# A change to a kernel

A Trainium2 kernel in raw Bass. Each change is traced through the code before it is run; then its result is given, and at the end why.

## The inputs

From the reference program:

~~~python
D_MODEL = 1024
BATCH = 1
SEQ = 1024
DEPTH = 1
MIX_WIDTH = D_MODEL
SB_HEADS = 8
SB_HEAD_DIM = 64
SB_WIDTH = SB_HEADS * SB_HEAD_DIM
SB_SCALE = SB_HEAD_DIM ** -0.5
MLA_HEADS = 4
QK_NOPE = 128
QK_ROPE = 64
V_DIM = 128
Q_LORA = 256
KV_LORA = 128
MLA_WIDTH = MLA_HEADS * V_DIM
MLA_SCALE = (QK_NOPE + QK_ROPE) ** -0.5
ROPE_BASE = 10000.0
IN_COLS = 3 * SB_WIDTH + Q_LORA + KV_LORA + QK_ROPE
D_FF = 4 * D_MODEL
BLOCK_Q = 128
NORM_EPS = 1e-6
_first_inputs = first_inputs
_narrow_inputs = first_inputs
MEM_LEN = 256
BRANCH_WIDTH = 512
N_BRANCHES = 5
GDN_HEADS = 4
GDN_HEAD_DIM = 128
GDN_CONV = 4
GDN_CHUNK = 64
CONF_WIDTH = 31
SWA_Q_HEADS = 8
SWA_KV_HEADS = 2
SWA_HEAD_DIM = 64
WINDOW = 128
REL_BUCKETS = 32
REL_MAX_DIST = 128
LRU_BLOCKS = 8
LRU_BLOCK_W = BRANCH_WIDTH // LRU_BLOCKS
LRU_CONV = 4
LRU_C = 8.0
XATTN_HEADS = 4
XATTN_HEAD_DIM = BRANCH_WIDTH // XATTN_HEADS
IN_COLS_2 = sum(SPLIT_SIZES)
_first_inputs_2 = second_inputs
def setup_inputs(seed=0):
    out = dict(first_inputs(seed))
    for name, value in second_inputs(seed + 1).items():
        if name != "x":
            out[name + "_2"] = value
    return out
def setup_inputs(seed=0):
    import zlib
    import numpy as np
    out = dict(_drawn_inputs(seed))
    spreads = {}
    factors = {'g_pre_2': 3.256,
     'g_post_2': 6.338,
     'b_in_2': 7.649,
     'a_log_2': 3.627,
     'a_dt_bias_2': 2.75,
     'a_norm_g_2': 26.596,
     'b_dw_b_2': 2.77,
     'b_ln_g_2': 29.917,
     'b_ln_b_2': 32.864,
     'c_sinks_2': 200.0,
     'rel_bias_2': 200.0,
     'd_conv_b_2': 62.376,
     'd_w_a_2': 64.0,
     'd_b_a_2': 64.0,
     'd_w_x_2': 64.0,
     'd_b_x_2': 42.896,
     'd_lambda_2': 56.408,
     'g_mem_2': 4.809,
     'd_conv_w_2': 8.0}
    for name, (base, spread) in spreads.items():
        noise = np.random.default_rng([zlib.crc32(name.encode()), seed]).standard_normal(out[name].shape)
        drawn = base * np.exp(spread * noise) if base else spread * noise
        out[name] = __import__('jax').numpy.asarray(drawn.astype(out[name].dtype))
    for name, factor in factors.items():
        out[name] = (out[name] * factor).astype(out[name].dtype)
    return out
~~~

## The kernel

This version passes the check below. Parts that the changes do not touch are left out, as marked.

~~~python
from collections import namedtuple
from contextlib import ExitStack, contextmanager
from math import pi
import numpy as np
import concourse.bass as bass
from concourse import mybir
F32 = mybir.dt.float32
I32 = mybir.dt.int32
F32R = mybir.dt.float32r
ALU = mybir.AluOpType
ACT = mybir.ActivationFunctionType
AX = mybir.AxisListType
P = 128
S = 1024
NB = S // P
D = 1024
DC = D // P
HALF = 512
QUARTER = S // 4
F_FF = 4 * D
SB_H, SB_D = 8, 64
MLA_H, NOPE, ROPE = 4, 128, 64
MLA_SCALE = float((NOPE + ROPE) ** -0.5)
Q_LORA, KV_LORA = 256, 128
MEM = 256
BW = 512
# ... lines 27 to 32 left out
C_ID = 0
C_ONE = C_ID + P
# ... lines 35 to 40 left out
C_SGN = C_FREQ + 1
C_EPS = C_SGN + 1
# ... lines 43 to 85 left out
A_SPLIT = A_RES + DC * S
A_WORK = A_SPLIT + 2 * DC * S
A_Y = A_WORK + 6 * S
A_T = A_Y + 2 * DC * S
A_END = 52800
class Split:
    def __init__(self, hi, lo):
        self.hi, self.lo = hi, lo
    def __getitem__(self, key):
        return Split(self.hi[key], self.lo[key])
class Mem:
    def __init__(self, nc):
        self.nc = nc
        self.base = nc.sbuf_base + (-nc.sbuf_base) % 32
        self.ps = nc.alloc_psum_tensor("psum", [P, 8, HALF], F32)[:, :, :]
        self.const = self.at("const", A_CONST, F32, C_W)
        self.par = self.at("par", A_PAR, F32, PAR_W)
        self.res = self.at("res", A_RES, F32, DC, S)
# ... lines 104 to 107 left out
        self.top, self.end = A_SPLIT, A_END
        self.split = self.take_split("normed", DC, S)
        self.raw = self.at("raw", A_WORK, F32, 2, S)
        self.weights = Split(self.at("w_hi", A_WORK + 2 * S, F32R, 2, S), self.at("w_lo", A_WORK + 4 * S, F32R, 2, S))
# ... lines 112 to 115 left out
    def c(self, at, w=P):
        return self.const[:, at:at + w]
    def p(self, name, k=0, w=1):
        at = PAR[name][0] + k
        return self.par[:, at:at + w]
    def clear(self, top=A_SPLIT, end=A_END):
        self.top, self.end = top, end
    def take(self, *shape):
        self.top += -self.top % 8
        v = self.at("buffer", self.top, F32, *shape)
        self.top += int(np.prod(shape))
        assert self.top <= self.end, self.top
        return v
# ... lines 129 to 145 left out
    pe.matmul(out, w.hi, x.hi, start=first, stop=False)
    pe.matmul(out, w.hi, x.lo, start=False, stop=False)
    return pe.matmul(out, w.lo, x.hi, start=False, stop=last)
def halves(v):
    return [v[:, h * HALF:(h + 1) * HALF] for h in range(2)]
class Pace:
    def __init__(self, *points):
        self.points = points
    def __call__(self, n):
        for (n0, t0), (n1, t1) in zip(self.points, self.points[1:]):
            if n <= n1:
                return t0 + (n - n0) * (t1 - t0) / (n1 - n0)
        return t1 + (n - n1) * (t1 - t0) / (n1 - n0)
SB_LIM = 30.0
def woven(*lanes):
    due = [[next(lane), n, lane] for n, lane in enumerate(lanes)]
    while due:
        turn = min(due, key=lambda entry: (entry[0], entry[1]))
        at = next(turn[2], None)
        if at is None:
            due.remove(turn)
        else:
            turn[0] = at
# ... lines 169 to 191 left out
FRONT = [("q", 0), ("k", 0), ("v", 0), ("q", 1), ("k", 1), ("v", 1), ("low", 0), ("low", 1), ("low", 2), ("low", 3),
         ("q", 2), ("k", 2), ("v", 2), ("q", 3), ("k", 3), ("v", 3)]
FRONT_TILES = [{"q": 0, "k": 4, "v": 8, "low": 12}[kind] + j for kind, j in FRONT]
BRANCHES = (0, 3, 2, 4, 1)
# ... lines 196 to 201 left out
class Feed:
    def __init__(self):
        self.slots, self.units = [], []
        self.passes("o", 0)
        for part in range(FF_PARTS):
# ... lines 207 to 221 left out
        self.done_at = {u.slot: n + 1 for n, u in enumerate(self.units)}
# ... lines 223 to 235 left out
    def adds(self, n):
        return n - self.ups(n)
def first_block(nc, m, d):
    ff = Feed()
# ... lines 240 to 242 left out
    N_FRONT = len(slots)
    slots += ff.slots
    first = [(0, 0), (1, 0), (0, 1), (1, 1)]
    units = first + [(j, h) for j in range(2, N_IN1) for h in range(2)]
    N = 32
# ... lines 248 to 251 left out
    m.clear(top=A_RES, end=A_SPLIT)
    x = m.res
    low, res = m.take(5, S), m.take(3, S)
    qr = m.at("q_rope", A_RES, F32, 4, S)
    vm = m.at("v_latent", A_RES + 4 * S, F32, NB, BW)
    xn = m.split
    m.clear(top=A_SPLIT, end=A_WORK)
# ... lines 259 to 261 left out
    mo_last = m.take(S)
    pr_even, pt_even = m.at("probs_even", A_WORK + 2 * S, F32, S), m.at("turned_even", A_WORK + 4 * S, F32, S)
    prs, pts = (pr_even, pr), (pt_even, pt)
    kn_parts = m.at("k_low", normed_at, F32, 2, S), m.at("k_high", normed_at + 3 * S, F32, 2, S)
    kv_parts = m.at("o_a", normed_at + 2 * S, F32, S), m.at("o_b", normed_at + 5 * S, F32, S)
# ... lines 267 to 273 stand in the diff
    m.clear(top=A_Y, end=A_T)
# ... lines 275 to 280 stand in the diff
    T = MLA_H * NB
    rows_order = list(range(NB))
    def row_of(t):
        return rows_order[t // MLA_H]
    small = m.take(3, T)
# ... lines 286 to 292 left out
    lsq = [res[:, 0], res[:, 1]]
    lroot = res[:, 2]
    z_ps = [m.ps[:, 2 * s:2 * s + 2, :] for s in range(2)]
    o_ps = m.ps[:, 4]
    gp = [m.ps[:, 5], m.ps[:, 6]]
# ... lines 298 to 305 stand in the diff
    step_at = [gemm_at + N * gemm_pace + 3.0]
# ... lines 307 to 313 stand in the diff
    OUT = [("sb", 0), ("sb", 1), ("mla", 0), ("mla", 1)]
    def out_ps(n):
        return m.ps[:, 7] if n == 3 else o_ps
    def scores(t):
        if row_of(t) < HALF // P:
# ... lines 319 to 335 left out
    first_z = ff.index("z", HALF_TILES[0], 0)
    z_half = m.at("z_half", A_Y, F32, DC, S)
# ... lines 338 to 344 stand in the diff
        return ff.adds(ff.index(kind, tile, half) + 1)
    def hidden_by(tile, half):
        return ff.ups(ff.index("up", tile, half) + 1)
    def sum_of(n):
# ... lines 349 to 355 stand in the diff
               "lat_summed", "lat_logged", "lat_rooted", "lat_scaled", "lat_hi", "lat_lo", "k_turned", "k_rope",
               "product_done", "kept", "q_turned", "q_rope", "s_first", "s_done", "max_done", "negated", "p_ready", "inverted",
# ... lines 358 to 360 left out
               "mlp_logged", "mlp_rooted", "mlp_scaled", "mlp_hi", "mlp_even", "mlp_odd", "gains_ready", "fin_squared",
# ... lines 362 to 368 stand in the diff
            q_rope, s_first, s_done, max_done, negated, p_ready, inverted, diagonal, t_done, t_low, t_high, l_done, l_copied,
# ... lines 370 to 374 left out
        staged, landed, stored = (staged_a, staged_b), (weights_a, weights_b), (stored_a, stored_b, stored_c)
        x_in, r_in = (x_a, x_b, x_c, x_d, x_e, x_f), (r_a, r_b, r_c, r_d)
# ... lines 377 to 382 left out
        def slot_due(n):
            if n - 2 < N_IN1:
                return pace(max(unit_at(n - 2, 0), unit_at(n - 2, 1)) + 1)
            if n - 2 < N_FRONT:
                return gemm_at + gemm_pace * {0: 8, 1: 16, 2: 32}[n - 2 - N_IN1]
            return stream(ff.done_at[n - 2 - N_FRONT])
        held = [j for j, (kind, _) in enumerate(FRONT) if kind != "low" or j == FRONT.index(("low", 3))]
        def turn(j):
            return held.index(j)
        def stores_before(r):
            return sum(t % 3 == r % 3 and FRONT[j][0] in "qk" for t, j in enumerate(held[:r]))
        @block.sync
# ... lines 395 to 408 stand in the diff
                    sp.dma_start(pos_i[32 * part:32 * part + 32].bitcast(I32),
                                 d["positions"][:, part * QUARTER:(part + 1) * QUARTER].partition_broadcast(32)).then_inc(pos_in, 16)
                yield 60.0
                sp.wait_ge(signed, 1)
# ... lines 413 to 416 left out
                yield step_at[T] + 60.0
                sp.wait_ge(l_done, T)
                sp.dma_start(m.const[:, C_LVL:C_W], d["consts"][:, C_LVL:C_W]).then_inc(levels_in, 16)
# ... lines 420 to 426 stand in the diff
                    if kind == "in1":
                        sp.dma_start(to, d["w_in1"][j]).then_inc(landed[n % 2], 16)
                    elif kind == "qn":
                        sp.dma_start(to, d["w_qn"]).then_inc(landed[n % 2], 16)
                    elif kind == "qr":
                        sp.dma_start(to, d["w_qr"]).then_inc(landed[n % 2], 16)
# ... lines 433 to 441 left out
            def stick():
                for i in range(SB_H // 2):
# ... lines 444 to 450 left out
                    to = staged[i % 2]
# ... lines 452 to 459 left out
            def latent():
                j = FRONT.index(("low", 3))
                yield pace(unit_at(j, 1) + 1) + 3.0
                sp.wait_ge(unit_kept, unit_at(j, 1) + 1)
                for part in range(2):
                    for half in range(2):
                        sp.dma_start(low[64 * half:64 * half + 64, 3 + part], res[64 * part:64 * part + 64, turn(j) % 3]).then_inc(kr_in, 16)
                yield T_LOW
                sp.wait_ge(unit_done, len(units))
                sp.wait_ge(tables_out, 128)
                sp.dma_start(tab, d["rope"].rearrange("a p t -> p a t")).then_inc(tab_in, 16)
# ... lines 471 to 484 left out
            def spill():
                for h in range(2):
                    cut = slice(h * HALF, (h + 1) * HALF)
                    for part in range(4):
                        yield d_end[h] + 14.0 + calm[h] * (DC + 1.2 * part)
# ... lines 490 to 516 stand in the diff
                        yield pace(n + kk / DC)
                        if kk == 0:
                            pe.wait_ge(w_lo, j + 1)
# ... lines 520 to 529 stand in the diff
                        pe.matmul(gp[n % 2], hi, xh, start=kk == 0, stop=False)
                        pe.matmul(gp[n % 2], hi, xl, start=False, stop=False)
                        mm = pe.matmul(gp[n % 2], lo, xh, start=False, stop=kk == DC - 1)
                    mm.then_inc(unit_done, 1)
            def values():
# ... lines 535 to 547 left out
            def stick():
                for u in range(U + 2):
                    if u < U:
                        yield plan.time(u, 0.0)
                        scores_of(u)
                    if 1 <= u <= U:
                        yield plan.time(u, 0.05)
                        sums_of(u - 1)
                    if u >= 2:
                        yield plan.time(u, 0.1)
                        values_of(u - 2)
# ... lines 559 to 596 left out
            def latent():
# ... lines 598 to 664 left out
            def scores_of_step(t):
# ... lines 666 to 679 left out
                rows, to = slice(64 * (h % 2), 64 * (h % 2) + 64), scores(t)
# ... lines 681 to 689 left out
            def outputs():
                for n in range(4):
                    yield t_out[n] + (3.5 if n < 3 else 9.0)
                    pe.wait_ge(out_added, 3 * n + 3)
                    if n == 0:
                        pe.wait_ge(o_kept, 2 * SB_H // 2)
                    if n >= 1:
                        pe.wait_ge(out_logged, n)
                    pe.matmul(out_ps(n), m.c(C_ONE), osum, start=True, stop=True).then_inc(out_summed, 1)
# ... lines 699 to 765 left out
        def _(act):
            act.preload_act_table_set(LN_EXP)
            def tables():
                yield 56.0
                act.wait_ge(reduced, 17)
                for j in range(2):
                    act.activation(table[:, j], red[:, j], ACT.Sin).then_inc(sines, 1)
                act.preload_act_table_set(LN_EXP)
# ... lines 774 to 801 stand in the diff
                    act.wait_ge(*slot_free(n))
                if n == N_FRONT + 1:
                    act.wait_ge(t_done, T - 1)
# ... lines 805 to 834 stand in the diff
                for i in range(SB_H // 2):
                    j = FRONT.index(("v", i))
                    for h in range(2):
                        yield pace(unit_at(j, h) + 1) + 3.5
                        act.wait_ge(v_turned, 2 * i + h + 1)
                        if i >= 1:
                            act.wait_ge(v_out, 16 * i)
                        else:
                            act.wait_ge(signed, 1)
                        act.activation(halves(vt)[h], l_ps, ACT.Copy).then_inc(v_kept, 1)
            def stick():
                for u in range(U + 1):
                    if u >= 1:
                        w = u - 1
                        c0 = plan.rounds[w][3]
                        yield plan.time(u, 0.15)
# ... lines 851 to 862 left out
            def latent():
# ... lines 864 to 892 left out
                for n in range(N):
# ... lines 894 to 901 left out
                    if kind == "qn":
                        to = halves(qn[:, j])[h]
                    elif kind == "qr":
                        to = halves(qr[:, j])[h]
                    elif kind == "kn":
                        to = halves(kn(j))[h]
                    else:
                        to = vm[:, j]
                    act.activation(to, m.ps[:, 5 + n % 3], ACT.Copy).then_inc(kept, 1)
                for t in range(T + 1):
# ... lines 912 to 919 left out
                    if t < T:
# ... lines 921 to 927 left out
                        act.activation(prs[t % 2][:, 0:n], scores(t)[:, 0:n], ACT.Exp, bias=nm[:, t:t + 1],
                                       scale=MLA_SCALE, accum_out=rs[:, t:t + 1]).then_inc(p_ready, 1)
            def outputs():
# ... lines 931 to 954 left out
            def hidden_units():
# ... lines 956 to 967 left out
            def z_halves():
                for i, j in enumerate(HALF_TILES):
                    n = first_z + i
                    yield stream(n + 1) + 0.2
                    act.wait_ge(feed_done, n + 1)
                    act.activation(halves(z_half[:, i])[0], m.ps[:, n % RING], ACT.Identity, bias=m.p("b_in", j)).then_inc(z_kept, 1)
            def mlp_sums():
                for h in range(2):
                    for j in range(DC):
                        yield stream(h * DC + j + 1) + 1.0
                        n = h * DC + j
                        act.wait_ge(joined, added_by("o", j, h))
                        if n >= 2:
                            act.wait_ge(mlp_added, sum_of(n - 2))
                        act.activation(squares[:, j % 2], halves(resid[:, j])[h], ACT.Square).then_inc(mlp_squared, 1)
            def mlp_roots():
                for h in range(2):
                    yield o_end[h] + 3.4
                    act.wait_ge(mlp_summed, h + 1)
                    act.activation(sums[h], n_ps, ACT.Ln, bias=m.c(C_EPS, 1), scale=1.0 / D).then_inc(mlp_logged, 1)
# ... lines 988 to 994 stand in the diff
                for h in range(2):
# ... lines 996 to 1005 left out
            def last_roots():
                for h in range(2):
# ... lines 1008 to 1018 left out
                    act.activation(root, root, ACT.Exp, scale=-0.5).then_inc(fin_rooted, 1)
                    yield d_end[h] + 7.8
                    act.wait_ge(pre_sum, h + 1)
                    act.activation(both_roots, both_roots, ACT.Ln, bias=m.c(C_EPS, 1), scale=1.0 / D).then_inc(pre_logged, 1)
                    act.wait_ge(pre_logged, h + 1)
                    act.activation(both_roots, both_roots, ACT.Exp, scale=-0.5).then_inc(pre_rooted, 1)
                    for j in range(DC):
# ... lines 1026 to 1044 stand in the diff
                    if n == N_FRONT + 1:
                        pool.wait_ge(l_done, T - 1)
                    pool.tensor_tensor(ws.lo[:, n % 2], raw[:, n % 2], ws.hi[:, n % 2].bitcast(F32), ALU.subtract).then_inc(w_lo, 1)
            def stick():
# ... lines 1049 to 1065 left out
            def outputs():
                for n, (kind, half) in enumerate(OUT):
                    source = so if kind == "sb" else mo
                    for j in range(4):
                        yield t_out[n] + 9.5 + 1.3 * j
                        to = 4 * (kind == "mla") + j
                        pool.wait_ge(out_hi, 4 * n + j + 1)
                        if n == 2 and j == 0:
                            pool.wait_ge(out_lo, 2 * 4)
                        pool.tensor_tensor(halves(ao.lo[:, to])[half], halves(source[j])[half], halves(ao.hi[:, to])[half].bitcast(F32),
                                           ALU.subtract).then_inc(out_lo, 1)
# ... lines 1077 to 1083 stand in the diff
                for h in range(2):
                    for j in range(1, DC, 2):
                        yield d_end[h] + 11.5 + calm[h] * j
# ... lines 1087 to 1093 stand in the diff
                count = 0
                def step(ins):
# ... lines 1096 to 1106 left out
                for j, shift in enumerate((0.25, 0.0)):
# ... lines 1108 to 1115 left out
                    if j == 0:
                        step(dve.tensor_scalar(red[:, j], red[:, j], pi / 2, None, ALU.add))
                    step(dve.tensor_scalar(red[:, j], red[:, j], lim, -lim, ALU.min, ALU.max))
                yield 57.0
                dve.wait_ge(sines, 2)
# ... lines 1121 to 1151 stand in the diff
                    part, z = soft[:, u % 3, :, c0:HALF], z_ps[u % 2][:, :, c0:HALF]
                    yield plan.time(u, 0.1)
                    dve.wait_ge(z_done, u + 1)
                    if u >= 3:
                        dve.wait_ge(arg_ready, u - 2)
                        dve.wait_ge(sum_ready, plan.sums(u - 3))
# ... lines 1158 to 1164 left out
                yield plan.time(U + 1, 0.25)
                keep(U - 1)
            def keep(u):
                i, g, kb, c0 = plan.rounds[u]
# ... lines 1169 to 1174 stand in the diff
                dve.wait_ge(lat_squared, 2)
                dve.tensor_tensor(lroot, lsq[0], lsq[1], ALU.add).then_inc(lat_added, 1)
                yield T_LOW + 7.0
                dve.wait_ge(tab_in, 16)
                dve.wait_ge(kr_in, 64)
                dve.tensor_tensor(kr, low[:, 3], tab[:, 0], ALU.mult).then_inc(k_turned, 1)
                dve.tensor_tensor(low[:, 4], low[:, 4], tab[:, 1], ALU.mult).then_inc(k_turned, 1)
# ... lines 1182 to 1206 left out
                for t in range(T + 2):
# ... lines 1208 to 1240 left out
                    if t >= 2:
# ... lines 1242 to 1245 left out
                        to = mo[w % MLA_H][:, b * P:(b + 1) * P]
# ... lines 1247 to 1249 left out
            def outputs():
# ... lines 1251 to 1265 left out
            def adds():
# ... lines 1267 to 1277 left out
            def hidden_units():
# ... lines 1279 to 1290 left out
            def mlp_sums():
                for h in range(2):
                    for j in range(1, DC):
                        yield stream(h * DC + j + 1) + 1.8
                        dve.wait_ge(mlp_squared, h * DC + j + 1)
                        if j >= 2:
                            dve.wait_ge(mlp_added, h * (DC - 1) + j - 1)
                        dve.tensor_tensor(sums[h], squares[:, 0] if j == 1 else sums[h], squares[:, j % 2], ALU.add).then_inc(mlp_added, 1)
# ... lines 1299 to 1305 stand in the diff
                                                 ALU.mult, ALU.mult).then_inc(mlp_scaled, 1)
                        if j % 2:
                            dve.wait_ge(mlp_hi, h * DC + j)
                            dve.tensor_tensor(halves(xn.lo[:, j - 1])[h], halves(scaled_x[:, j - 1])[h],
                                              halves(xn.hi[:, j - 1])[h].bitcast(F32), ALU.subtract).then_inc(mlp_even, 1)
            def last_sums():
# ... lines 1312 to 1325 left out
            def last_roots():
                for h in range(2):
# ... lines 1328 to 1338 left out
                    for j in range(DC):
# ... lines 1340 to 1342 left out
                        if j % 2:
                            dve.wait_ge(u_hi, h * DC + j)
                            dve.tensor_tensor(halves(xn.lo[:, j - 1])[h], halves(scaled_x[:, j - 1])[h],
                                              halves(xn.hi[:, j - 1])[h].bitcast(F32), ALU.subtract).then_inc(u_even, 1)
                    for j in range(DC):
                        yield d_end[h] + 10.2 + calm[h] * (DC + 0.6 * j)
# ... lines 1349 to 1355 stand in the diff
    return column.unsqueeze(2).to_broadcast([P, 4, P])
def over_heads(square):
# ... lines 1358 to 1373 left out
        elif func in (ACT.Silu, ACT.Sigmoid, ACT.Sqrt, ACT.Tanh):
# ... lines 1375 to 1379 left out
        self.slots, self.units = [], []
# ... lines 1381 to 1389 left out
        self.done_at = {u.slot: n + 1 for n, u in enumerate(self.units)}
        self.slots += [("gate", BRANCHES[0] * DC), ("gate", BRANCHES[0] * DC + 1)]
    def index(self, kind, tile, half=1):
        return next(n for n, u in enumerate(self.units) if (u.kind, u.tile, u.half) == (kind, tile, half))
Z_TILE = (T_AZ, T_BZ, T_CZ, T_DZ, T_EZ)
T_BAND, T_MEM, T_LRU, T_DELTA, T_PERIOD, T_AFTER, T_CONFORM, T_END = 90.0, 20.0, 70.0, 272.0, 46.0, 716.0, 968.0, 1013.0
# ... lines 1396 to 1413 left out
def mixer_phase(nc, m, d):
    st = Stream(IN2_ORDER)
    pace = Pace((0, 0.0), (34, 250.0), (86, T_AFTER), (len(st.units), T_END))
# ... lines 1417 to 1420 left out
    held = [j for j in IN2_ORDER if j != "ab" and not 16 <= j < 24]
# ... lines 1422 to 1427 left out
    m.clear(top=A_RES, end=A_SPLIT)
    res, ga, gb, acc, u = m.take(3, S), m.take(S), m.take(S), m.take(S), m.take(S + wide_pad)
    ab, ab_raw, ab_w = m.take(NB, 8), m.take(DC, 8), m.take_split("ab", DC, 8)
    sx, se, sw, sw2, sacc, sea = (m.take(NB * 4 + 4) for _ in range(6))
    m.clear(top=shared)
# ... lines 1433 to 1440 left out
    m.clear(top=chain)
# ... lines 1442 to 1448 left out
    m.clear(top=shared)
    bias, mem_k, mem_v = m.take(8, 2 * P), m.take(BT, MEM), m.take(MEM // P, BW)
# ... lines 1451 to 1454 left out
    gp = [m.ps[:, n] for n in range(2)]
# ... lines 1456 to 1474 left out
    with phase(nc, "weights_a", "weights_b", "w_hi", "w_lo", "unit_done", "kept_act", "zeroed", "short_chain",
# ... lines 1476 to 1510 left out
        landed, stored = (weights_a, weights_b), (stored_a, stored_b, stored_c)
# ... lines 1512 to 1519 left out
        def _(sp):
            def weights():
# ... lines 1522 to 1528 stand in the diff
                    if kind == "in2":
                        sp.dma_start(to, d["w_in2"][j]).then_inc(landed[n % 2], 16)
                    else:
                        sp.dma_start(to, d["w_gate"][j]).then_inc(landed[n % 2], 16)
# ... lines 1533 to 1657 left out
        def _(pe):
            def gemm():
# ... lines 1660 to 2450 left out
        self.slots, self.units, self.starts, self.at, self.tick = [], [], [], 0.0, tick
# ... lines 2452 to 2469 left out
        self.done_at = {u.slot: n + 1 for n, u in enumerate(self.units)}
# ... lines 2471 to 2479 left out
def merge_phase(nc, m, d):
    st = Merge(5.5)
    N, RING = len(st.units), 6
    gate_bias = m.p("b_gate", 0, 40)
    merged, res = m.res, m.res
    raw, ws = m.raw, m.weights
    shared = A_Y
    m.clear(top=shared)
    y, raw_y, raw_z, sg = m.take_split("y", BT, S), m.take(4, S), m.take(4, S), m.take(2, S)
    m.clear(top=shared)
    out, sq, total = m.take(DC, S), m.take(2, HALF), m.take(2, HALF)
# ... lines 2491 to 2501 left out
        turn = BRANCHES.index(tile // DC)
# ... lines 2503 to 2514 left out
        def slot_due(n):
            return st.end(st.done_at[n - 2] - 1) if n >= 2 else -4.0 + n
# ... lines 2517 to 2612 left out
            def norm():
                for h in range(2):
                    yield out_end[h] + 3.0
                    pe.wait_ge(gathered, (DC - 1) * (h + 1))
                    if h:
                        pe.wait_ge(logged, 1)
                    pe.matmul(n_sum, m.c(C_ONE), total[:, h], start=True, stop=True).then_inc(summed, 1)
# ... lines 2620 to 2623 left out
            def weights():
                for n in range(2, len(st.slots)):
                    yield slot_due(n) + 0.1
                    act.wait_ge(landed[n % 2], 16 * (n // 2))
                    act.wait_ge(unit_done, st.done_at[n - 2])
                    run(ws.hi[:, n % 2], raw[:, n % 2], ACT.Copy).then_inc(w_hi, 1)
# ... lines 2630 to 2694 left out
            def weights():
                for n in range(2, len(st.slots)):
                    yield slot_due(n) + 1.3
                    pool.wait_ge(w_hi, n - 1)
                    pool.tensor_tensor(ws.lo[:, n % 2], raw[:, n % 2], ws.hi[:, n % 2].bitcast(F32), ALU.subtract).then_inc(w_lo, 1)
            def outputs():
                for h in range(2):
                    for j in range(DC):
                        if not by_pool(j):
                            continue
                        yield out_end[h] + 6.0 + (2.0 if h == 0 else 0.7) * (j + 1)
                        q = h * DC + j
                        part = halves(out[:, j])[h]
                        pool.wait_ge(scaled, q + 1)
                        pool.wait_ge(res_in[q % 4], 16 * (q // 4 + 1))
                        pool.tensor_tensor(part, part, halves(res[:, j])[h], ALU.add).then_inc(done_pool, 1)
# ... lines 2711 to 2836 left out
        part = [a[..., qkv[0]:qkv[1]], a[..., dx[0]:dx[1]], pairs]
# ... lines 2838 to 2893 left out
~~~

## The check

Each version is built for the chip and then run in the instruction-level simulator with its race detector on. The run must end, and the outputs must be finite and agree with the reference within bounds. A version can fail by a data race, a semaphore race, a deadlock, NaN or inf, wrong values, a read of memory that it has not written, or a refusal by the build. The simulator fills memory that was never written with NaN and refuses most reads of bytes that still belong to an earlier tile. The race detector takes semaphore waits and drains, with what follows from them, as order. Queue order serves between TensorE's matmuls and transposes, except in the row-tile case below; on another engine it does not order a compute instruction's write after an earlier compute instruction's read, whatever the distance. It also counts as data races, when nothing orders them, two engines on one PSUM bank and 32-partition quadrant, reads included; two matmuls from different row tiles of one tiling mode into one bank and quadrant; and two Pool instructions in which different Q7 cores both read or both write the same 16 partitions, the cores being counted from each operand's start partition. A wait on an engine's compute instruction covers its earlier compute instructions. Most reads of SBUF or PSUM bytes last written under another tensor's name are refused, padding included.

## Change 1, to the kernel above

~~~diff
--- before.py
+++ after.py
@@ -267,7 +267,7 @@
     def kn(h):
         return kn_parts[h // 2][:, h % 2]
     m.clear(top=A_Y, end=A_T)
-    sq, total, plain = m.take(2, HALF), m.take(2, HALF), m.take(2, HALF)
+    sq = m.take(4, HALF)
     m.clear(top=A_T)
     table, pos, ang, turns, red = m.take(3, QUARTER), m.take(QUARTER), m.take(QUARTER), m.take(QUARTER), m.take(2, QUARTER)
     pos_i = turns
@@ -275,6 +275,7 @@
     q, k, v = m.take(2, S), m.take(2, S), m.take(2, NB, P)
     soft, run, aw = m.take(3, 2, HALF), m.take(2, 2, HALF), m.take(2, 2, HALF)
     so_three = m.take(3, S)
+    total = [halves(so_three[:, 2])[h] for h in range(2)]
     ao = Split(m.at("attended_hi", A_Y, F32R, DC, S), m.at("attended_lo", A_Y + DC * S, F32R, DC, S))
     m.clear(top=A_T)
     so_last, vt = m.take(S), m.take(S)
@@ -298,8 +299,8 @@
     s_ps = m.ps[:, 5:7, :].rearrange("p a f -> p (a f)")
     z_first = m.ps[:, 0:2, :].rearrange("p a f -> p (a f)")
     l_ps = m.ps[:, 7]
-    pace = Pace((0, 25.0), (2, 37.0), (4, 52.0), (len(units), 235.0))
-    plan = Rounds(104.0, 9.0)
+    pace = Pace((0, 9.5), (2, 20.5), (4, 31.5), (len(units), 214.5))
+    plan = Rounds(83.5, 9.0)
     U, per_pair = plan.n, plan.per_pair
     T_LOW = pace(len(units)) + 2.0
     gemm_at, gemm_pace = T_LOW + 24.0, 2.0
@@ -307,7 +308,9 @@
     for t in range(T + 2):
         narrow = (plan.at[U] + 2.0 - step_at[0]) / (T // 2)
         step_at.append(step_at[-1] + (narrow if t < T // 2 else 0.7 + 0.76 * (row_of(min(t, T - 1)) + 1)))
-    t_norm1 = (14.0, 30.0)
+    t_root = (18.0, 29.5)
+    hi_due = [4.2, 4.8, 6.6, 7.2, 9.2, 9.8, 11.8, 12.4, 16.6, 17.2, 20.0, 20.6, 21.2, 21.8, 22.4, 23.0]
+    t_square = [8.0, 8.6, 10.4, 11.0, 14.2, 14.8, 15.4, 16.0] + [23.8 + 0.6 * j for j in range(DC)]
     t_out = [plan.at[U] + 12.0, plan.at[U] + 26.0, plan.at[U] + 40.0, step_at[T + 2]]
     def in_step(t, share):
         return step_at[t] + share * (step_at[t + 1] - step_at[t])
@@ -338,7 +341,7 @@
     last_down = (FF_PARTS - 1) * DC
     RING, TICK = 6, 5.5
     stream = Pace((0, step_at[T] + 1.0), (len(ff.units), step_at[T] + 1.0 + TICK * len(ff.units)))
-    calm = (2.2, 1.1)
+    calm, ease = (2.2, 1.1), (2.75, 1.1)
     o_end = [stream(DC * (h + 1)) for h in range(2)]
     d_end = [stream(ff.index("down", last_down + DC - 1, h) + 1) for h in range(2)]
     def added_by(kind, tile, half):
@@ -349,7 +352,7 @@
         h, j = n // DC, n % DC
         return h * (DC - 1) + max(j, 1)
     with phase(nc, "params_in", "consts_in", "levels_in", "x_a", "x_b", "x_c", "x_d", "x_e", "x_f", "pos_in", "reduced", "sines", "signed", "tables_out",
-               "squared", "gathered", "added", "summed", "logged", "rooted", "scaled", "hi_done", "lo_even", "lo_odd",
+               "squared", "gathered", "added", "summed", "logged", "rooted", "hi_done", "lo_done",
                "weights_a", "weights_b", "w_hi", "w_lo", "unit_done", "unit_kept", "stored_a", "stored_b", "stored_c",
                "v_turned", "v_kept", "v_out", "kr_in", "staged_a", "staged_b", "z_done", "low_done", "exp_done", "ln_done",
                "sp_ready", "sum_ready", "arg_ready", "a_ready", "av_done", "o_kept", "tab_in", "lat_squared", "lat_added",
@@ -362,7 +365,7 @@
                "pre_squared", "fin_added", "pre_added", "sums_done", "fin_logged", "fin_inverse", "fin_rooted", "pre_sum",
                "pre_logged", "pre_rooted", "roots_ready", "u_scaled", "u_hi", "u_even", "u_odd", "res_ready", "spilled", "z_kept", "z_out") as (
             block, params_in, consts_in, levels_in, x_a, x_b, x_c, x_d, x_e, x_f, pos_in, reduced, sines, signed, tables_out, squared, gathered,
-            added, summed, logged, rooted, scaled, hi_done, lo_even, lo_odd, weights_a, weights_b, w_hi, w_lo, unit_done,
+            added, summed, logged, rooted, hi_done, lo_done, weights_a, weights_b, w_hi, w_lo, unit_done,
             unit_kept, stored_a, stored_b, stored_c, v_turned, v_kept, v_out, kr_in, staged_a, staged_b, z_done, low_done,
             exp_done, ln_done, sp_ready, sum_ready, arg_ready, a_ready, av_done, o_kept, tab_in, lat_squared, lat_added,
             lat_summed, lat_logged, lat_rooted, lat_scaled, lat_hi, lat_lo, k_turned, k_rope, product_done, kept, q_turned,
@@ -395,14 +398,13 @@
         def _(sp):
             def inputs():
                 yield -9.0
+                sp.dma_start(m.par, d["params"]).then_inc(params_in, 16)
                 for part in range(6):
                     h, width = (0, 2) if part < 4 else (1, 4)
                     at = 2 * part if part < 4 else 4 * (part - 4)
+                    yield -8.0 + part
                     if part == 2:
                         sp.dma_start(m.const[:, 0:C_LVL], d["consts"][:, 0:C_LVL]).then_inc(consts_in, 16)
-                    if part == 4:
-                        yield -6.0
-                        sp.dma_start(m.par, d["params"]).then_inc(params_in, 16)
                     sp.dma_start(x[:, at:at + width, h * HALF:(h + 1) * HALF],
                                  d["x"][at * P:(at + width) * P, h * HALF:(h + 1) * HALF].rearrange("(k p) t -> p k t", p=P)).then_inc(x_in[part], 16)
                 for part in range(4):
@@ -420,7 +422,7 @@
                 sp.wait_ge(levels_in, 16)
             def weights():
                 for n, (kind, j) in enumerate(slots):
-                    yield slot_due(n) - (6.0 if n >= N_FRONT + 2 else 0.0) if n >= 2 else -7.0 + 3.0 * n
+                    yield slot_due(n) - (6.0 if n >= N_FRONT + 2 else 0.0) if n >= 2 else -7.5 + 3.0 * n
                     if n >= 2:
                         sp.wait_ge(w_lo, n - 1)
                     to = raw[:, n % 2]
@@ -490,27 +492,28 @@
                         sp.wait_ge(res_ready, DC * h + 2 * part + 2)
                         sp.dma_start(d["res"][2 * part:2 * part + 2, :, cut].rearrange("k p t -> p k t"),
                                      resid[:, 2 * part:2 * part + 2, cut]).then_inc(spilled, 16)
-                sp.wait_ge(spilled, 128)
             def z_stores():
                 for i, j in enumerate(HALF_TILES):
                     yield stream(first_z + i + 1) + 1.0
                     sp.wait_ge(z_kept, i + 1)
                     sp.dma_start(halves(d["in2"][j])[0], halves(z_half[:, i])[0]).then_inc(z_out, 16)
+                yield stream(len(ff.units)) + 40.0
                 sp.wait_ge(z_out, 16 * len(HALF_TILES))
+                sp.wait_ge(spilled, 128)
             woven(inputs(), weights(), stick(), values_out(), latent(), residual(), spill(), z_stores())
         @block.tensor
         def _(pe):
             def norm():
                 for j in range(DC):
-                    yield t_norm1[0] - 6.0 + j
+                    yield t_square[j] + 1.3
                     if j == 0:
                         pe.wait_ge(consts_in, 16)
                     pe.wait_ge(squared, j + 1)
-                    pe.matmul(l_ps, m.c(C_ONE), sq[:, j % 2], start=j == 0, stop=j == DC - 1).then_inc(gathered, 1)
-                yield t_norm1[1] + 2.0
+                    pe.matmul(l_ps, m.c(C_ONE), sq[:, j % 4], start=j == 0, stop=j == DC - 1).then_inc(gathered, 1)
+                yield t_root[1] - 0.2
                 pe.wait_ge(added, DC - 1)
                 pe.wait_ge(logged, 1)
-                pe.matmul(l_ps, m.c(C_ONE), total[:, 1], start=True, stop=True).then_inc(summed, 1)
+                pe.matmul(l_ps, m.c(C_ONE), total[1], start=True, stop=True).then_inc(summed, 1)
             def gemm():
                 for n, (j, h) in enumerate(units):
                     for kk in range(DC):
@@ -520,10 +523,7 @@
                             if n >= 2:
                                 pe.wait_ge(unit_kept, n - 1)
                         if n in (0, 2):
-                            if kk % 2:
-                                pe.wait_ge(lo_odd, 4 * h + kk // 2 + 1)
-                            else:
-                                pe.wait_ge(lo_even, 4 * h + kk // 2 + 1)
+                            pe.wait_ge(lo_done, DC * h + kk + 1)
                         cut = slice(kk * P, (kk + 1) * P)
                         hi, lo = ws.hi[:, j % 2, cut], ws.lo[:, j % 2, cut]
                         xh, xl = halves(xn.hi[:, kk])[h], halves(xn.lo[:, kk])[h]
@@ -774,28 +774,33 @@
             def norm():
                 for h in range(2):
                     for j in range(DC):
-                        yield t_norm1[h] - 8.0 + j
+                        n = h * DC + j
+                        yield t_square[n]
                         act.wait_ge(x_in[4 + j // 4 if h else j // 2], 16)
-                        n = h * DC + j
-                        if n >= DC + 2:
-                            act.wait_ge(added, max(j - 2, 1))
-                        elif n >= 2:
-                            act.wait_ge(gathered, n - 1)
-                        act.activation(sq[:, n % 2], halves(x[:, j])[h], ACT.Square).then_inc(squared, 1)
+                        if n >= DC + 4:
+                            act.wait_ge(added, j - 4 if j > 4 else 1)
+                        elif n >= 4:
+                            act.wait_ge(gathered, n - 3)
+                        act.activation(sq[:, n % 4], halves(x[:, j])[h], ACT.Square).then_inc(squared, 1)
             def norm_roots():
                 for h in range(2):
-                    yield t_norm1[h] + 3.5
+                    yield t_root[h]
                     if h == 0:
                         act.wait_ge(gathered, DC)
                     else:
                         act.wait_ge(summed, 1)
-                    act.activation(total[:, h], l_ps, ACT.Ln, bias=m.c(C_EPS, 1), scale=1.0 / D).then_inc(logged, 1)
+                    act.activation(total[h], l_ps, ACT.Ln, bias=m.c(C_EPS, 1), scale=1.0 / D).then_inc(logged, 1)
                     act.wait_ge(logged, h + 1)
-                    act.activation(total[:, h], total[:, h], ACT.Exp, scale=-0.5).then_inc(rooted, 1)
+                    act.activation(total[h], total[h], ACT.Exp, scale=-0.5).then_inc(rooted, 1)
+            def highs():
+                for h in range(2):
                     for j in range(DC):
-                        yield t_norm1[h] + 6.0 + 1.2 * j
-                        act.wait_ge(scaled, h * DC + j + 1)
-                        act.activation(halves(xn.hi[:, j])[h], plain[:, j % 2], ACT.Copy).then_inc(hi_done, 1)
+                        n = h * DC + j
+                        yield hi_due[n]
+                        if n == 0:
+                            act.wait_ge(params_in, 16)
+                        act.wait_ge(x_in[4 + j // 4 if h else j // 2], 16)
+                        act.activation(halves(xn.hi[:, j])[h], halves(x[:, j])[h], ACT.Copy, scale=m.p("attn_g", j)).then_inc(hi_done, 1)
             def high(n):
                 act.wait_ge(landed[n % 2], 16 * (n // 2) + 16)
                 if n >= 2:
@@ -805,30 +810,14 @@
                 act.activation(ws.hi[:, n % 2], raw[:, n % 2], ACT.Copy).then_inc(w_hi, 1)
             def weights():
                 for n in range(len(slots)):
-                    yield step_at[T] + 4.0 if n == N_FRONT + 1 else slot_due(n) + (0.1 if n >= N_FRONT + 2 else 0.9) if n >= 2 else 15.9 + 12.0 * n
+                    yield step_at[T] + 4.0 if n == N_FRONT + 1 else slot_due(n) + (0.1 if n >= N_FRONT + 2 else 0.9) if n >= 2 else 5.4 + 7.7 * n
                     high(n)
-            def gemm():
+            def keys_out():
                 for n, (j, h) in enumerate(units):
-                    yield max(pace(n + 1) + 0.2, t_norm1[0] + 15.0 + 0.1 * n)
                     kind, i = FRONT[j]
-                    act.wait_ge(unit_done, n + 1)
-                    if n in (0, 2):
-                        act.wait_ge(scaled, DC * (h + 1))
-                    if kind == "low" and i < 3:
-                        act.activation(halves(low[:, i])[h], gp[n % 2], ACT.Copy).then_inc(unit_kept, 1)
-                        continue
-                    r = turn(j)
-                    if h == 0 and r >= 3:
-                        before = held[r - 3]
-                        if FRONT[before][0] == "v":
-                            act.wait_ge(v_turned, 2 * FRONT[before][1] + 2)
-                        elif FRONT[before][0] == "low":
-                            act.wait_ge(kr_in, 64)
-                        else:
-                            act.wait_ge(stored[r % 3], 16 * stores_before(r))
-                    act.activation(halves(res[:, r % 3])[h], gp[n % 2], ACT.Copy,
-                                   scale=float(SB_D ** -0.5) if kind == "q" else 1.0).then_inc(unit_kept, 1)
                     if h == 1 and kind in ("q", "k"):
+                        yield pace(n + 1) + 1.5
+                        r = turn(j)
                         act.wait_ge(unit_kept, n + 1)
                         act.dma_start(d["in1"][i + (SB_H // 2 if kind == "k" else 0)], res[:, r % 3]).then_inc(stored[r % 3], 16)
             def values():
@@ -988,7 +977,7 @@
                     act.wait_ge(mlp_logged, h + 1)
                     act.activation(sums[h], sums[h], ACT.Exp, scale=-0.5).then_inc(mlp_rooted, 1)
                     for j in range(DC):
-                        yield o_end[h] + 6.0 + 1.1 * j
+                        yield o_end[h] + 6.0 + ease[h] * j
                         act.wait_ge(mlp_scaled, h * DC + j + 1)
                         act.activation(halves(xn.hi[:, j])[h], halves(scaled_x[:, j])[h], ACT.Copy).then_inc(mlp_hi, 1)
             def last_sums():
@@ -1026,19 +1015,12 @@
                         yield d_end[h] + 10.8 + calm[h] * j
                         act.wait_ge(u_scaled, h * DC + j + 1)
                         act.activation(halves(xn.hi[:, j])[h], halves(scaled_x[:, j])[h], ACT.Copy).then_inc(u_hi, 1)
-            woven(norm(), norm_roots(), tables(), stick(), latent(), outputs(), values(), gemm(), hidden_units(), z_halves(), mlp_sums(), mlp_roots(), last_sums(), last_roots(), weights())
+            woven(norm(), norm_roots(), highs(), tables(), stick(), latent(), outputs(), values(), keys_out(), hidden_units(), z_halves(), mlp_sums(), mlp_roots(), last_sums(), last_roots(), weights())
         @block.gpsimd
         def _(pool):
-            def norm():
-                for h in range(2):
-                    for j in range(1, DC, 2):
-                        yield t_norm1[h] + 6.7 + 1.2 * j
-                        pool.wait_ge(hi_done, h * DC + j + 1)
-                        pool.tensor_tensor(halves(xn.lo[:, j])[h], plain[:, j % 2], halves(xn.hi[:, j])[h].bitcast(F32),
-                                           ALU.subtract).then_inc(lo_odd, 1)
             def weights():
                 for n in range(len(slots)):
-                    yield step_at[T] + 7.0 if n == N_FRONT + 1 else slot_due(n) + (1.3 if n >= N_FRONT + 2 else 2.0) if n >= 2 else 16.5 + 12.0 * n
+                    yield step_at[T] + 7.0 if n == N_FRONT + 1 else slot_due(n) + (1.3 if n >= N_FRONT + 2 else 2.0) if n >= 2 else 0.2 + 0.1 * n
                     pool.wait_ge(w_hi, n + 1)
                     if n >= 2:
                         pool.wait_ge(*slot_free(n))
@@ -1077,7 +1059,7 @@
             def mlp_low():
                 for h in range(2):
                     for j in range(1, DC, 2):
-                        yield o_end[h] + 6.7 + 1.1 * j
+                        yield o_end[h] + 6.7 + ease[h] * j
                         pool.wait_ge(mlp_hi, h * DC + j + 1)
                         pool.tensor_tensor(halves(xn.lo[:, j])[h], halves(scaled_x[:, j])[h], halves(xn.hi[:, j])[h].bitcast(F32),
                                            ALU.subtract).then_inc(mlp_odd, 1)
@@ -1087,7 +1069,7 @@
                         pool.wait_ge(u_hi, h * DC + j + 1)
                         pool.tensor_tensor(halves(xn.lo[:, j])[h], halves(scaled_x[:, j])[h], halves(xn.hi[:, j])[h].bitcast(F32),
                                            ALU.subtract).then_inc(u_odd, 1)
-            woven(norm(), stick(), outputs(), mlp_low(), weights())
+            woven(stick(), outputs(), mlp_low(), weights())
         @block.vector
         def _(dve):
             def tables():
@@ -1121,31 +1103,44 @@
                 dve.tensor_scalar(table[:, 2], table[:, 1], -1.0, None, ALU.mult).then_inc(signed, 1)
             def norm():
                 for j in range(1, DC):
-                    yield t_norm1[1] - 7.0 + j
+                    yield t_square[DC + j] + 0.7
                     dve.wait_ge(squared, DC + j + 1)
                     if j >= 2:
                         dve.wait_ge(added, j - 1)
-                    dve.tensor_tensor(total[:, 1], sq[:, 0] if j == 1 else total[:, 1], sq[:, j % 2], ALU.add).then_inc(added, 1)
-            def norm_scales():
+                    dve.tensor_tensor(total[1], sq[:, 0] if j == 1 else total[1], sq[:, j % 4], ALU.add).then_inc(added, 1)
+            def lows():
                 for h in range(2):
                     for j in range(DC):
-                        yield t_norm1[h] + 5.5 + 1.2 * j
                         n = h * DC + j
-                        if j == 0:
-                            dve.wait_ge(rooted, h + 1)
-                        if n == 0:
-                            dve.wait_ge(params_in, 16)
-                        if n >= 2:
-                            if j % 2:
-                                dve.wait_ge(lo_odd, n // 2)
-                            else:
-                                dve.wait_ge(lo_even, n // 2)
-                        dve.scalar_tensor_tensor(plain[:, j % 2], halves(x[:, j])[h], m.p("attn_g", j), total[:, h], ALU.mult,
-                                                 ALU.mult).then_inc(scaled, 1)
-                        if j % 2:
-                            dve.wait_ge(hi_done, n)
-                            dve.tensor_tensor(halves(xn.lo[:, j - 1])[h], plain[:, 0], halves(xn.hi[:, j - 1])[h].bitcast(F32),
-                                              ALU.subtract).then_inc(lo_even, 1)
+                        yield hi_due[n] + 0.7
+                        dve.wait_ge(hi_done, n + 1)
+                        dve.scalar_tensor_tensor(halves(xn.lo[:, j])[h], halves(x[:, j])[h], m.p("attn_g", j),
+                                                 halves(xn.hi[:, j])[h].bitcast(F32), ALU.mult, ALU.subtract).then_inc(lo_done, 1)
+            def gemm():
+                for n, (j, h) in enumerate(units):
+                    yield max(pace(n + 1) + 0.2, t_root[0] + 1.5)
+                    kind, i = FRONT[j]
+                    dve.wait_ge(unit_done, n + 1)
+                    if n in (0, 2):
+                        dve.wait_ge(rooted, h + 1)
+                        dve.wait_ge(lo_done, DC * (h + 1))
+                    if kind == "low" and i < 3:
+                        dve.tensor_tensor(halves(low[:, i])[h], gp[n % 2], total[h], ALU.mult).then_inc(unit_kept, 1)
+                        continue
+                    r = turn(j)
+                    if h == 0 and r >= 3:
+                        before = held[r - 3]
+                        if FRONT[before][0] == "v":
+                            dve.wait_ge(v_turned, 2 * FRONT[before][1] + 2)
+                        elif FRONT[before][0] == "low":
+                            dve.wait_ge(kr_in, 64)
+                        else:
+                            dve.wait_ge(stored[r % 3], 16 * stores_before(r))
+                    to = halves(res[:, r % 3])[h]
+                    if kind == "q":
+                        dve.scalar_tensor_tensor(to, gp[n % 2], float(SB_D ** -0.5), total[h], ALU.mult, ALU.mult).then_inc(unit_kept, 1)
+                    else:
+                        dve.tensor_tensor(to, gp[n % 2], total[h], ALU.mult).then_inc(unit_kept, 1)
             def stick():
                 for u in range(U):
                     i, g, kb, c0 = plan.rounds[u]
@@ -1169,6 +1164,8 @@
                 dve.wait_ge(av_done, u + 1)
                 if i == SB_H // 2 - 1 and g == 0:
                     dve.wait_ge(tables_out, 128)
+                if i == 2 and g == 0:
+                    dve.wait_ge(unit_kept, len(units))
                 dve.tensor_copy(so[i][:, g * HALF:(g + 1) * HALF], o_ps).then_inc(o_kept, 1)
             def latent():
                 yield T_LOW + 4.0
@@ -1299,7 +1296,7 @@
             def mlp_scales():
                 for h in range(2):
                     for j in range(DC):
-                        yield o_end[h] + 5.4 + 1.1 * j
+                        yield o_end[h] + 5.4 + ease[h] * j
                         if j == 0:
                             dve.wait_ge(mlp_rooted, h + 1)
                         dve.scalar_tensor_tensor(halves(scaled_x[:, j])[h], halves(resid[:, j])[h], m.p("mlp_g", j), sums[h],
@@ -1349,7 +1346,7 @@
                         part = halves(resid[:, j])[h]
                         dve.wait_ge(u_scaled, h * DC + j + 1)
                         dve.scalar_tensor_tensor(part, part, m.p("final_g", j), root, ALU.mult, ALU.mult).then_inc(res_ready, 1)
-            woven(norm(), norm_scales(), stick(), latent(), outputs(), tables(), adds(), hidden_units(), mlp_sums(), mlp_scales(), last_sums(), last_roots())
+            woven(norm(), lows(), gemm(), stick(), latent(), outputs(), tables(), adds(), hidden_units(), mlp_sums(), mlp_scales(), last_sums(), last_roots())
 def heads(v):
     return v.rearrange("p (h f) -> p h f", h=4)
 def wide(column):
@@ -1522,7 +1519,7 @@
                 for n, (kind, j) in enumerate(st.slots):
                     if n < 2:
                         continue
-                    yield pace(st.done_at[n - 2])
+                    yield pace(st.done_at[n - 2]) - 6.0
                     if n >= 4:
                         sp.wait_ge(w_lo, n - 3)
                     to = raw[:, n % 2]
~~~

### Trace

1. Hunks in order.
- Buffers: `sq` grows to 4 halves. `total` becomes two halves of `so_three[:, 2]`. `plain` goes.
- Schedule: `pace` and `plan` shift earlier by about 20.5. `t_norm1` gives way to `t_root`, `hi_due`, `t_square`. `ease` is added.
- Semaphores: `scaled`, `lo_even`, `lo_odd` go and `lo_done` comes.
- SP: the params DMA moves first, weight times move, and the final `spilled` wait moves into `z_stores`.
- PE: `norm` uses `sq[:, j % 4]` and `total[1]`. `gemm` waits `lo_done`.
- ACT: squares rotate over 4 slots, `highs` is new, `gemm` is replaced by `keys_out`.
- Pool: `norm` is removed and weights are due earlier.
- DVE: `norm_scales` becomes `lows`, `gemm` moves here, and `keep` gains a `unit_kept` wait.
- The MLP times use `ease`. The mixer weight loads are due 6.0 earlier.

2. Do the four `sq` slots rotate safely? For n = 4..11, `act.wait_ge(gathered, n - 3)`: n=4 rewrites slot 0, read by the first matmul, value 1. n=11 rewrites slot 3, read by the eighth, value 8. For h=1, j=4 rewrites slot 0 and waits `added` 1, the add that reads slots 0 and 1. j=5 rewrites slot 1, also 1. j=6 waits 2 and j=7 waits 3, the adds that read those slots. The rotation holds.

3. Does a gemm result overwrite `x` too early? `low, res = m.take(5, S), m.take(3, S)` begin at A_RES, where `x` lies, so `res[:, 0]` is x chunk 5. Before its first write DVE waits `rooted` 1 and `lo_done` 8. `rooted` 1 follows `gathered` 8, hence the squares; `lo_done` 8 follows `hi_done` 8 and the lows. For half 1 the waits are `rooted` 2 and `lo_done` 16, which cover the same readers. The removed ACT waits on `scaled` are replaced.

4. Is `l_ps` shared safely? PE's `summed` matmul waits `logged` 1, the Ln that read the bank. The second Ln waits `summed` 1. Nothing overlaps.

5. Is `gp` drained before reuse? PE at n >= 2 waits `unit_kept` n-1, now incremented by DVE. n=2 waits 1, and DVE's unit 0 frees bank 5. The reader and the writer of each bank are ordered.

6. `total` lies in `so[2]`, written later by `keep`. `if i == 2 and g == 0: dve.wait_ge(unit_kept, len(units))` covers the last gemm reads if g=0 comes first, a round order that lies in left-out lines.

7. Now the DVE queue order, since `gemm` and `norm` share that engine for the first time. `woven` resumes the lane with the smallest due time, and the instructions enter one in-order queue. The PSUM page of the Trainium skill states that VectorE's queue is strict FIFO, so a blocked wait holds everything behind it.

8. Due times of DVE `norm`, `t_square[DC + j] + 0.7` with `t_square[8 + j] = 23.8 + 0.6 * j`: j=1 at 25.1, j=2 at 25.7, j=3 at 26.3, j=4 at 26.9, j=5 at 27.5, j=6 at 28.1, j=7 at 28.7.

9. Due times of DVE `gemm`, `max(pace(n + 1) + 0.2, t_root[0] + 1.5)`. The second argument is 19.5. n=0: `pace(1)` is 15.0, so 19.5. n=1: `pace(2)` is 20.5, so 20.7. n=2: `pace(3)` lies between (2, 20.5) and (4, 31.5), so 20.5 + 1 * 11.0 / 2 = 26.0, and the due time is 26.2.

10. Unit 0 first. At 19.5 DVE waits `unit_done` 1, `rooted` 1, `lo_done` 8. The root is due on ACT at 18.0 and needs `gathered` 8 from PE at 17.3. DVE's lows 0..7 are due by 13.1. PE's unit 0 runs from 9.5 to 14.3, on `lo_done` 1..8 and `w_lo` 1, and weight high 0 is due on ACT at 5.4. That unit passes.

11. Unit 2 is `first[2]` = (0, 1), so h=1. At 26.2, `if n in (0, 2): dve.wait_ge(rooted, h + 1)` puts a wait for `rooted` 2 into DVE's queue. The lows are all ahead (the last is due at 23.7), but of the adds only j=1 and j=2 are ahead. Adds j=3 to 7 (26.3 to 28.7) are emitted behind this wait.

12. Who raises `rooted` to 2? ACT's second Exp, after `act.wait_ge(summed, 1)` and the Ln. Who raises `summed`? PE's matmul after `pe.wait_ge(added, DC - 1)`, that is 7. Who raises `added`? Only DVE `norm`, one per add. With two adds issued it stands at 2, and the other five sit behind the wait for `rooted` 2.

13. Could another path break the cycle? `rooted` is incremented only in `norm_roots`; half 0 gives 1. The order of lanes breaks ties only, and 26.2 is below 26.3, so no tie applies. PE's sums cannot come from elsewhere. ACT squares j=4 and j=5 (n=12, 13) need `added` 1 and j=6 needs 2, so they pass; j=7 needs `added` 3, never reached. The circle is closed: DVE waits for ACT, ACT for PE, PE for DVE.

14. The remaining places, briefly. `keys_out` waits `unit_kept` before storing. Pool weights wait `w_hi`, so their early due time only fixes order. The `spilled` wait still stands at the end of SP's work. `highs` passes a [P, 1] scale to Copy, and ScalarE accepts a per-partition pointer scale. `lows` has two SBUF tensor inputs starting at partition 0, one quadrant.

15. Weighing: the cycle of steps 11 to 13 does not depend on timing, since issue order is fixed when the code is generated. Buffer rotation, x reuse and the banks close. The forecast is that the kernel hangs early in the first block, with DVE held at unit 2.

Verdict before the run: it deadlocks (chance of passing: 3 in 100).

### Result

The version deadlocked.

~~~text
DeadlockException: Deadlock detected!
simulate(): machine quiescent with 5 timeline(s) still parked — deadlock:
  Core 0: ACT waits for DVE, DVE waits for ACT.
  Core 0: ACT is stuck at I-6966 (DMACopy, kernel.py:822): unit_kept_165 (Sem127) is 2 and must be >= 3. DVE I-9233 (TensorScalarPtr, kernel.py:1141) would add 1, but comes 1 instruction after I-9232, where DVE is stuck; 29 more instructions would add to it.
  Core 0: DVE is stuck at I-9232 (EventSemaphore, just before kernel.py:1141): rooted_165 (Sem119) is 1 and must be >= 2. ACT I-6973 (Activation, kernel.py:794) would add 1, but comes 4 instructions after I-6966, where ACT is stuck.
  Core 0: PL is stuck at I-8617 (EventSemaphore, just before kernel.py:1029): w_hi_165 (Sem124) is 3 and must be >= 4. ACT I-6976 (Activation, kernel.py:810) would add 1, but comes 6 instructions after I-6966, where ACT is stuck; 110 more instructions would add to it.
  Core 0: SP is stuck at I-190 (DMACopy, kernel.py:461): v_kept_165 (Sem132) is 0 and must be >= 2. ACT I-6981 (Activation, kernel.py:833) would add 1, but comes 9 instructions after I-6966, where ACT is stuck; 7 more instructions would add to it.
  Core 0: PE is stuck at I-649 (EventSemaphore, just before kernel.py:516): added_165 (Sem116) is 2 and must be >= 7. DVE I-9236 (TensorTensor, kernel.py:1110) would add 1, but comes 3 instructions after I-9232, where DVE is stuck; 4 more instructions would add to it.
~~~

## Trying a fix

PE's line, `added` 2 of 7 behind DVE's wait for `rooted` 2, is the circle of steps 11 to 13. The ACT line adds one those steps omit: `keys_out` for n=2 is due at `pace(3) + 1.5` = 27.5 and waits `unit_kept` 3, ahead of ACT's second root at 29.5. The repair puts both after `t_root[1]`; moving DVE alone leaves the ACT circle. The same slip waits further on: `values` on ACT is due at `pace(5) + 3.5` = 41.5 and waits `signed`, while ACT's own Sin stays at 56.0 and DVE's `signed` at 57.0; formerly it was due at 62.0. That wait guards `vt` over `ang`, `turns` and `red`. Moving those three into `so_three[:, 1]` removes the need, whatever DVE's left-out due times are.

~~~diff
--- before.py
+++ after.py
@@ -270,5 +270,7 @@
     sq = m.take(4, HALF)
     m.clear(top=A_T)
-    table, pos, ang, turns, red = m.take(3, QUARTER), m.take(QUARTER), m.take(QUARTER), m.take(QUARTER), m.take(2, QUARTER)
+    table, pos = m.take(3, QUARTER), m.take(QUARTER)
+    m.clear(top=A_T - 2 * S, end=A_T)
+    ang, turns, red = m.take(QUARTER), m.take(QUARTER), m.take(2, QUARTER)
     pos_i = turns
     m.clear(top=A_Y, end=A_T)
@@ -817,5 +819,5 @@
                     kind, i = FRONT[j]
                     if h == 1 and kind in ("q", "k"):
-                        yield pace(n + 1) + 1.5
+                        yield max(pace(n + 1) + 1.5, t_root[1] + 2.5)
                         r = turn(j)
                         act.wait_ge(unit_kept, n + 1)
@@ -829,6 +831,4 @@
                         if i >= 1:
                             act.wait_ge(v_out, 16 * i)
-                        else:
-                            act.wait_ge(signed, 1)
                         act.activation(halves(vt)[h], l_ps, ACT.Copy).then_inc(v_kept, 1)
             def stick():
@@ -1119,5 +1119,5 @@
             def gemm():
                 for n, (j, h) in enumerate(units):
-                    yield max(pace(n + 1) + 0.2, t_root[0] + 1.5)
+                    yield max(pace(n + 1) + 0.2, t_root[h] + 1.5)
                     kind, i = FRONT[j]
                     dve.wait_ge(unit_done, n + 1)
~~~

DVE's unit 2 moves to 31.0, behind the last add at 28.7, and ACT's store to 32.0, behind the root at 29.5. The moved scratch fills 1024 floats, exactly `so_three[:, 1]`; `keep` on DVE writes there only after DVE's wait for `sines` 2, which follows `reduced` 17. `vt` then has no earlier user. Left-out round times and latent waits remain the main risk, above all `keep`'s wait for every `unit_kept`. Chance of passing: 66 in 100.

The patched version passed the check.

The pass confirms that the circles of the first run are gone and that no fault shows in the moved scratch; the patched version was not run on a chip. The patch cures the fault, and gives up only the earlier due times of unit 2's drain (26.2) and store (27.5). No run tested the `signed` part alone. Its 41.5 and 62.0 take `len(units)` as 32, which rests on the left-out `N_IN1`.

## Why change 1 failed

The rule comes from the code and the Trainium skill's PSUM page: ScalarE and VectorE queues are strict FIFO, so a blocked wait holds what was emitted behind it, and `woven` emits by due time.

In the kernel before change 1 ACT itself drained the units, with unit 2 due at 44.7, behind its second root at 33.5 and behind DVE's last add at 30.0. Likewise `values` came after the Sin at 56.0; the change moved `pace` and left the table times where they were.

A chip would hang too (not run): the DMA page places a DMA's wait on the issuing sequencer.

The trace in hindsight. The verdict was right, but the trace reached one real cycle and missed the pair that the message names. Step 11 decided it, with step 12: DVE takes the wait for `rooted` 2 ahead of five adds.

Step 13, "DVE waits for ACT, ACT for PE, PE for DVE", is a real circle of dependencies, but not where ACT stopped: ACT was parked at the store, ahead of its wait for `summed`.

Step 14 closed `keys_out` without comparing its due time with that of the second root. No step looked at `values`, whose `signed` wait had moved ahead of the Sin.

Step 1, "shift earlier by about 20.5", is false for the first `pace` points: 25.0 to 9.5 is 15.5 and 37.0 to 20.5 is 16.5.

Step 6 rested on left-out round order. The first run stopped too early to test it; the patched version passed with that wait as it stood.

To carry over. When a change moves work to another engine or retimes lanes merged by due time, compare, on each engine, the due time of every new or moved wait with the due times of the instructions that its producer chain needs from that same queue, DMA waits issued from a compute engine and waits of lanes that the change left alone included.
